# A change to a kernel

A Trainium2 kernel in Tile. Each change is traced through the code before it is run; then its result is given, and at the end why.

## The inputs

From the reference program:

~~~python
D_MODEL = 1024
BATCH = 1
SEQ = 1024
DEPTH = 1
CHUNK = 64
Q_BLOCK = 128
NORM_EPS = 1e-6
MLA_HEADS = 8
MLA_Q_RANK = 384
MLA_KV_RANK = 256
MLA_NOPE = 64
MLA_ROPE = 32
MLA_QK_DIM = MLA_NOPE + MLA_ROPE
MLA_V = 64
ROPE_THETA = 10000.0
FOX_HEADS = 8
FOX_HEAD_DIM = 64
FOX_WIDTH = FOX_HEADS * FOX_HEAD_DIM
SSM_HEADS = 16
SSM_HEAD_DIM = 64
SSM_INNER = SSM_HEADS * SSM_HEAD_DIM
SSM_GROUPS = 2
SSM_STATE = 128
SSM_CONV = 4
SSM_XBC = SSM_INNER + 2 * SSM_GROUPS * SSM_STATE
D_FF = 2816
FFN_CONV = 3
N_BRANCH = 3
MLA_OUT = MLA_HEADS * MLA_V
MLA_IN = MLA_Q_RANK + MLA_KV_RANK + MLA_ROPE
FOX_IN = 3 * FOX_WIDTH + FOX_HEADS
SSM_IN = SSM_INNER + SSM_XBC + SSM_HEADS
GATE_IN = N_BRANCH * D_MODEL
D_IN = MLA_IN + FOX_IN + SSM_IN + GATE_IN
kernel_name = "hybrid_mla_fox_ssd_gated_block"
~~~

The reference program's inputs, by name, type and shape:

~~~text
x: float32 [1, 1024, 1024]
positions: int32 [1, 1024]
norm_mix_g: float32 [1, 1024]
w_in: float32 [1, 1024, 7864]
b_gate: float32 [1, 3072]
mla_q_norm_g: float32 [1, 384]
mla_w_uq: float32 [1, 384, 768]
mla_kv_norm_g: float32 [1, 256]
mla_w_ukv: float32 [1, 256, 1024]
mla_q_gain: float32 [1, 96]
mla_k_gain: float32 [1, 96]
fox_q_gain: float32 [1, 64]
fox_k_gain: float32 [1, 64]
fox_b_f: float32 [1, 8]
ssm_conv_w: float32 [1, 4, 1536]
ssm_conv_b: float32 [1, 1536]
ssm_dt_bias: float32 [1, 16]
ssm_A_log: float32 [1, 16]
ssm_D: float32 [1, 16]
ssm_norm_g: float32 [1, 1024]
w_br_mla: float32 [1, 512, 1024]
w_br_fox: float32 [1, 512, 1024]
w_br_ssm: float32 [1, 1024, 1024]
w_out: float32 [1, 1024, 1024]
norm_ffn_g: float32 [1, 1024]
ffn_w_up: float32 [1, 1024, 5632]
ffn_conv_w: float32 [1, 3, 5632]
ffn_conv_b: float32 [1, 5632]
ffn_w_down: float32 [1, 2816, 1024]
~~~

## The kernel

This version passes the check below. Parts that the changes do not touch are left out, as marked.

~~~python
import math
from contextlib import ExitStack
import numpy as np
import concourse.bass as bass
import concourse.tile as tile
from concourse import mybir
from concourse.masks import make_identity
from concourse._compat import with_exitstack
F32 = mybir.dt.float32
F32R = mybir.dt.float32r
BF16 = mybir.dt.bfloat16
I32 = mybir.dt.int32
AF = mybir.ActivationFunctionType
ALU = mybir.AluOpType
AX = mybir.AxisListType.X
PSUM = bass.MemoryType.PSUM
DRAM = bass.MemoryType.DRAM
P = 128
D = 1024
S = 1024
NT = S // P
NK = D // P
EPS = 1e-6
MAGIC = 12582912.0
RSQRT_MAGIC = 0x5F3759DF
NEG = -1.0e30
C_Q, C_KV, C_FQ, C_F, C_Z, C_XBC, C_DT, C_G = 0, 384, 672, 2208, 2216, 3240, 4776, 4792
FF = 2816
NFF = FF // P
NFH = NFF // 2
def f32(ap):
    return ap.bitcast(F32)
@with_exitstack
def block_kernel(ctx: ExitStack, tc: tile.TileContext, x, positions, norm_mix_g, w_in, b_gate,
# ... lines 35 to 39 left out
    V, A, G, T, SY = nc.vector, nc.scalar, nc.gpsimd, nc.tensor, nc.sync
    def TP(name, bufs, **kw):
        if kw.get("space") != DRAM:
            kw["reuse_waits"] = "tile"
        return tc.tile_pool(name=name, bufs=bufs, **kw)
    cp = ctx.enter_context(TP("const", 1))
    phn = ctx.enter_context(ExitStack())
    hp = phn.enter_context(TP("hn", 1))
# ... lines 48 to 51 left out
    def const(shape, dt, name):
        return (cp if name in keep else cp2).tile(shape, dt, name=name, tag=name)
    def scratch(shape, name, dt=F32):
        return dp.tile(shape, dt, name=name, tag=name)
# ... lines 56 to 69 left out
    cp.tile([P, 8], F32, name="lead", tag="lead")
    rp0 = ctx.enter_context(TP("lead_r", 1, side="right"))
    rp0.tile([P, 24], F32, name="leadr", tag="leadr")
    ident = const([P, P], F32, "ident")
    make_identity(nc, ident)
    cp2.tile([P, 8], F32, name="lead2", tag="lead2")
    identb = const([P, P], BF16, "identb")
    G.tensor_copy(identb, ident)
    ones = const([P, P], F32, "ones")
    G.memset(ones, 1.0)
    tri = const([P, P], F32, "tri")
    G.affine_select(out=tri, in_=ones, compare_op=ALU.is_ge, fill=0.0, base=0,
                    pattern=[[1, P]], channel_multiplier=-1)
    strict = const([P, P], F32, "strict")
    G.affine_select(out=strict, in_=ones, compare_op=ALU.is_gt, fill=0.0, base=0,
                    pattern=[[-1, P]], channel_multiplier=1)
    mssd = const([P, 4, P], BF16, "mssd")
    G.memset(mssd, 0.0)
    G.affine_select(out=mssd, in_=mssd, compare_op=ALU.is_ge, fill=NEG, base=0,
                    pattern=[[0, 4], [1, P]], channel_multiplier=-1)
    mfox = const([P, P], BF16, "mfox")
    G.memset(mfox, 0.0)
    G.affine_select(out=mfox, in_=mfox, compare_op=ALU.is_ge, fill=NEG, base=0,
                    pattern=[[-1, P]], channel_multiplier=1)
    mmla = const([P, P], BF16, "mmla")
    G.memset(mmla, 0.0)
    G.memset(mmla[0:64, 64:128], NEG)
    def bcast(src, n, name, pool=None):
        t = (pool or cp2).tile([P, n], F32, name=name, tag=name, bufs=1)
        SY.dma_start(t, src.partition_broadcast(P))
        return t
    pc_g = const([P, 84], F32, "pc_g")
    pc_f1 = const([P, 88], F32, "pc_f1")
    pc_f2 = const([P, 88], F32, "pc_f2")
    pc_n = const([P, NK], F32, "pc_n")
    gq_col = const([96, 1], F32, "gq_col")
    gk_col = const([96, 1], F32, "gk_col")
    fq_col = const([P, 1], F32, "fq_col")
    fk_col = const([P, 1], F32, "fk_col")
    cnt = [0]
    def uid(s):
        cnt[0] += 1
        return f"{s}_{cnt[0]}"
    def split(h, l, src, he=None, le=None):
        he = he or A
        le = le or V
        i = A.activation(h, src, AF.Copy) if he is A else he.tensor_copy(h, src)
        return i, le.tensor_sub(l, src, f32(h))
    def rsqrt(pool, y, v, n):
        yi = pool.tile([P, n], I32, name=uid("rs_i"), tag="rs_i")
        V.tensor_single_scalar(yi, v.bitcast(I32), 1, op=ALU.logical_shift_right)
        V.tensor_scalar(y.bitcast(I32), yi, -1, RSQRT_MAGIC, op0=ALU.mult, op1=ALU.add)
        vh = pool.tile([P, n], F32, name=uid("rs_v"), tag="rs_v")
        V.tensor_scalar_mul(vh, v, -0.5)
        for _ in range(3):
            t = pool.tile([P, n], F32, name=uid("rs_t"), tag="rs_t")
# ... lines 126 to 131 left out
    def mm3(ps, lh, ll, rh, rl, nk):
        n = 3 * nk
        i = 0
        for k in range(nk):
            for a, b in ((lh, rh), (lh, rl), (ll, rh)):
                T.matmul(ps, a(k), b(k), start=(i == 0), stop=(i == n - 1))
                i += 1
    def alloc_hn():
        h = [hp.tile([P, NK, 512], F32R, name=uid("hnh"), tag=f"hnh{i}") for i in range(2)]
        l = [hp.tile([P, NK, 512], F32R, name=uid("hnl"), tag=f"hnl{i}") for i in range(2)]
        return h, l
    def norm_tile(pool, tag, spool, psp, xt, gbc, h, l, t, ptag):
        wide = t > 1
        if wide:
            xg = pool.tile([P, D], F32, name=uid("xg"), tag="xg", bufs=1)
            G.tensor_mul(xg, xt, gbc)
        xn = pool.tile([P, D], F32, name=uid("xn"), tag=tag)
        ss = spool.tile([P, 1], F32, name=uid("nss"), tag="nss")
        A.activation(xn, xt, AF.Square, accum_out=ss)
        v = spool.tile([P, 1], F32, name=uid("nv"), tag="nv")
        V.tensor_scalar(v, ss, 1.0 / D, EPS, op0=ALU.mult, op1=ALU.add)
        r = spool.tile([P, 1], F32, name=uid("nr"), tag="nr")
        rsqrt(spool, r, v, 1)
        if wide:
            A.activation(xn, xg, AF.Copy, scale=r)
        else:
            V.scalar_tensor_tensor(out=xn, in0=xt, scalar=r, in1=gbc, op0=ALU.mult, op1=ALU.mult)
        half, c0 = t // 4, (t % 4) * P
        for g in range(2):
            pt = psp.tile([P, 4, P], F32, name=uid("pt"), tag=ptag, bufs=2)
# ... lines 162 to 169 left out
    def tok(hl, t):
        half, c0 = t // 4, (t % 4) * P
        return lambda k: hl[half][:, k, c0:c0 + P]
    w_inv = w_in[0].rearrange("(k p) c -> p k c", p=P)
    small = const([P, NT, 24], F32, "small")
    pjp = ExitStack()
    psp = pjp.enter_context(TP("psb", 1, space=PSUM))
    def acc(name="acc", tag="mm"):
        return psp.tile([P, 512], F32, name=uid(name), tag=tag, bufs=4 if tag == "mm" else 2)
    def tps(shape=None):
        return psp.tile(shape or [P, 4, P], F32, name=uid("tp"), tag="tp", bufs=2)
    def rotary(rp):
        def rt():
            return rp.tile([P, NT, 16], F32, name=uid("rt"), tag="rt", bufs=8)
        def rts(a, m, b):
            o = rt()
            G.tensor_scalar(o, a, float(m), float(b), op0=ALU.mult, op1=ALU.add)
            return o
        def radd(a, b):
            o = rt()
            G.tensor_add(o, a, b)
            return o
        def rround(a, m):
            return rts(rts(a, m, MAGIC), 1.0, -MAGIC)
        pos_i = rp.tile([P, NT], I32, name="pos_i", tag="pos_i", bufs=1)
        SY.dma_start(pos_i, positions.rearrange("o (t p) -> p (o t)", p=P))
        pos_f = rp.tile([P, NT], F32, name="pos_f", tag="pos_f", bufs=1)
        tc.keep_in_program_order(G.tensor_copy(pos_f, pos_i))
        invt = rp.tile([P, 16], F32, name="invt", tag="invt", bufs=1)
# ... lines 199 to 201 left out
        ang = rt()
        G.tensor_mul(ang, pos_f.unsqueeze(2).to_broadcast([P, NT, 16]),
                     invt.unsqueeze(1).to_broadcast([P, NT, 16]))
        TWO_PI = 2.0 * math.pi
        def parts(c):
            p1 = round(c * 2.0 ** 8) / 2.0 ** 8
            p2 = round((c - p1) * 2.0 ** 19) / 2.0 ** 19
            return p1, p2, c - p1 - p2
        CP = parts(TWO_PI)
        def reduced(n, c):
            k = rround(n, c / TWO_PI)
            r = None
            for pc, p2 in zip(parts(c), CP):
                d = radd(rts(n, pc, 0.0), rts(k, -p2, 0.0))
                r = d if r is None else radd(r, d)
            return r
# ... lines 218 to 231 left out
        rc = rt()
        V.tensor_scalar(rc, r, lim, -lim, op0=ALU.min, op1=ALU.max)
        ra = rt()
        V.scalar_tensor_tensor(out=ra, in0=rc, scalar=-1.0, in1=rc, op0=ALU.mult, op1=ALU.max)
        hpi = rp.tile([P, 1], F32, name="hpi", tag="hpi", bufs=1)
        G.memset(hpi, math.pi / 2)
        A.activation(sin, rc, AF.Sin)
        A.activation(cos, ra, AF.Sin, bias=hpi, scale=-1.0)
    def columns(rp):
        pr = rp.tile([84, P], F32, name="pr_g", tag="pr", bufs=1)
# ... lines 242 to 244 left out
        pt = psp.tile([P, 84], F32, name="pcp", tag="tp", bufs=2)
        T.transpose(pt, pr, ident[0:84, 0:84])
        A.activation(pc_g, pt, AF.Copy, scale=0.5)
        for dst, srcs in ((pc_f1, (ffn_conv_w[:, 0, :], ffn_conv_w[:, 1, :])),
                          (pc_f2, (ffn_conv_w[:, 2, :], ffn_conv_b))):
            pr = rp.tile([88, P], F32, name=uid("pr_f"), tag="pr", bufs=1)
            for i, s in enumerate(srcs):
                SY.dma_start(pr[44 * i:44 * i + 44, :], s.rearrange("o (r p) -> (o r) p", p=P))
            pt = psp.tile([P, 88], F32, name=uid("pcp"), tag="tp", bufs=2)
            T.transpose(pt, pr, ident[0:88, 0:88])
            A.activation(dst, pt, AF.Copy)
        pr = rp.tile([NK, P], F32, name="pr_n", tag="prn", bufs=1)
        SY.dma_start(pr, ssm_norm_g.rearrange("o (r p) -> (o r) p", p=P))
        pt = psp.tile([P, NK], F32, name="pcn", tag="tp", bufs=2)
# ... lines 259 to 272 left out
    cos = chp.tile([P, NT, 16], F32, name="cos", tag="cos")
    sin = chp.tile([P, NT, 16], F32, name="sin", tag="sin")
    ssk = chp.tile([P, P], F32, name="ssk", tag="ssk")[:, 0:NT]
    krs = chp.tile([P, NT, 32], F32, name="krs", tag="krs")
    def four(n):
        return chp.tile([P, 4, 5, P], F32R, name=uid(n), tag=n)
# ... lines 279 to 282 left out
    with ExitStack() as p0:
# ... lines 284 to 288 left out
        def wsplit(pool, tag, shape, pieces):
            h = pool.tile(shape, F32R, name=tag + "h", tag=tag + "h", bufs=1)
            l = pool.tile(shape, F32R, name=tag + "l", tag=tag + "l", bufs=1)
            for k, c0, c1, srcs in pieces:
                raw = mp.tile([P, 1, 512], F32, name=uid("raw"), tag="raw", bufs=3)[:, 0, :]
                for a, b, src in srcs:
                    SY.dma_start(raw[:, a:b], src)
                split(h[:, k, c0:c1], l[:, k, c0:c1], raw[:, 0:c1 - c0])
            return h, l
        def load_x(t):
            xt = ap_.tile([P, D], F32, name=uid("xt"), tag="xt", bufs=3)
            SY.dma_start(xt, x[0, t * P:(t + 1) * P, :])
            xts.append(xt)
        w1h, w1l = (mp.tile([P, NK, 384], F32R, name=n, tag=n, bufs=1) for n in ("w1h", "w1l"))
        w2h, w2l = (mp.tile([P, NK, 312], F32R, name=n, tag=n, bufs=1) for n in ("w2h", "w2l"))
        def load_cols(k0, k1, c0=0, c1=672):
            if k1 <= 6:
                raw = wraw[k0 // 3][:, k0 % 3:k0 % 3 + k1 - k0, :]
            elif k1 == 7:
                raw = mp.tile([P, 1, 672], F32, name=uid("raw"), tag="sq", bufs=1)
            else:
                raw = mp.tile([P, 1, 512], F32, name=uid("raw"), tag="raw", bufs=3)[:, :, 0:c1 - c0]
            SY.dma_start(raw, w_inv[:, k0:k1, C_Q + c0:C_Q + c1])
            return k0, k1, c0, c1, raw
        def split_cols(k0, k1, c0, c1, raw):
            if c0 == 0:
                split(w1h[:, k0:k1, :], w1l[:, k0:k1, :], raw[:, :, 0:384])
            if c1 == 672:
                split(w2h[:, k0:k1, 0:288], w2l[:, k0:k1, 0:288], raw[:, :, 384 - c0:672 - c0])
# ... lines 318 to 322 left out
        rfd = mp.tile([P, NK, 24], F32, name="rfd", tag="rfd", bufs=1)
# ... lines 324 to 333 left out
        for t in range(NT):
# ... lines 335 to 347 left out
            sq = mp.tile([P, 672], F32, name=uid("sq"), tag="sq", bufs=1)
            ss = mp.tile([P, 2], F32, name=uid("ss"), tag="ss")
# ... lines 350 to 354 left out
            v = mp.tile([P, 2], F32, name=uid("v2"), tag="v2")
            V.tensor_scalar(v[:, 0:1], ss[:, 0:1], 1.0 / 384, EPS, op0=ALU.mult, op1=ALU.add)
            V.tensor_scalar(v[:, 1:2], ss[:, 1:2], 1.0 / 256, EPS, op0=ALU.mult, op1=ALU.add)
            r = mp.tile([P, 2], F32, name=uid("r2"), tag="r2")
            rsqrt(mp, r, v, 2)
            cn = mp.tile([P, 640], F32, name=uid("cn"), tag="cn", bufs=1)
# ... lines 361 to 379 left out
    def f32r_halves(w):
        return w.rearrange("p a b c -> p (a b c)")[:, 0:NK * 256].rearrange("p (k c) -> p k c", c=256)
    def load_v(h, l, c0):
        for k in range(0, NK, 2):
            raw = fvp.tile([P, 2, 256], F32, name=uid("raw"), tag="vr", bufs=2)
            SY.dma_start(raw, w_inv[:, k:k + 2, C_FQ + 1024 + c0:C_FQ + 1280 + c0])
            split(h[:, k:k + 2, :], l[:, k:k + 2, :], raw)
        return h, l
    def values(t, c0, vt):
        vh, vl = vcols[c0 // 256]
        p = acc("fxv", "mv")[:, 0:256]
        mm3(p, tok(hnh, t), tok(hnl, t), lambda k: vh[:, k, :], lambda k: vl[:, k, :], NK)
        split(vt[:, :, 0:64], vt[:, :, 64:128], p.rearrange("p (h d) -> p h d", d=64))
        SY.dma_start(fv_d[t * P:(t + 1) * P, c0 // 64:c0 // 64 + 4, :], f32(vt))
    raws = []
    def load512(c0):
        for k in range(0, NK, 2):
            if c0 == C_Z:
                raw = zrp.tile([P, 2, 512], F32, name=uid("raw"), tag="zr", bufs=4)
            else:
                raw = f32(fpl.tile([P, 2, 512], F32R, name=uid("raw"), tag=("wh", "wl")[k // 2 % 2]))
            SY.dma_start(raw, w_inv[:, k:k + 2, c0:c0 + 512])
            raws.append((k, raw))
    def heads_turn(t, qn, kn):
        for src, col, dsts in ((qn, gq_col, (q_h, q_l)), (kn, gk_col, (k_h, k_l))):
            for g in range(2):
# ... lines 406 to 408 left out
                sh = mp.tile([96, 4, P], F32R, name=uid("sh"), tag="sh")
                sl = mp.tile([96, 4, P], F32R, name=uid("sl"), tag="sl")
# ... lines 411 to 415 left out
    with ExitStack() as pm:
# ... lines 417 to 421 left out
        def rope(eng, dst, src, t, n):
            c = cos[:, t:t + 1, :].to_broadcast([P, n, 16])
            s = sin[:, t:t + 1, :].to_broadcast([P, n, 16])
            a, b = src[:, :, 0:16], src[:, :, 16:32]
            for op, o, u, w in ((eng.tensor_sub, dst[:, :, 0:16], c, s), (eng.tensor_add, dst[:, :, 16:32], s, c)):
                t1, t2 = (mp.tile([P, n, 16], F32, name=uid("rp"), tag=f"rp{i}_{n}", bufs=1) for i in (1, 2))
                eng.tensor_mul(t1, a, u)
                eng.tensor_mul(t2, b, w)
                op(o, t1, t2)
        vcols = [load_v(*(fvp.tile([P, NK, 256], F32R, name=n, tag=n) for n in ("vh", "vl")), 0)]
        for t in range(NT):
            if t == 5:
                vcols.append(load_v(*(f32r_halves(four(n)) for n in ("chA", "clA")), 256))
            qn = mp.tile([P, 8, 96], F32, name=uid("qn"), tag="qn")
            kv = mp.tile([P, 8, 64], F32, name=uid("kv"), tag="kv")
            vv = mp.tile([P, 8, P], F32R, name=uid("vv"), tag="vv", bufs=1)
# ... lines 438 to 453 left out
            sq = mp.tile([P, 8, 96], F32, name=uid("sq"), tag="sq", bufs=1)
            A.activation(sq, qn, AF.Square)
            ssq = mp.tile([P, 16], F32, name=uid("ssq"), tag="ssq")
            V.reduce_sum(ssq[:, 0:8], sq, axis=AX)
            kn = mp.tile([P, 8, 96], F32, name=uid("kn"), tag="kn")
# ... lines 459 to 461 left out
            vq = mp.tile([P, 16], F32, name=uid("vq"), tag="vq")
            V.tensor_scalar(vq, ssq, 1.0 / 96, EPS, op0=ALU.mult, op1=ALU.add)
            rq = mp.tile([P, 16], F32, name=uid("rq"), tag="rq")
# ... lines 465 to 467 left out
            qr = mp.tile([P, 8, 32], F32, name=uid("qr"), tag="qr", bufs=1)
            G.tensor_mul(qr, qn[:, :, 64:96], grq.unsqueeze(1).to_broadcast([P, 8, 32]))
            rope(G, qn[:, :, 64:96], qr, t, 8)
            krg = mp.tile([P, 1, 32], F32, name=uid("krg"), tag="krg", bufs=1)
            G.tensor_mul(krg, krs[:, t:t + 1, :], grk.unsqueeze(1))
            krr = mp.tile([P, 1, 32], F32, name=uid("krr"), tag="krr", bufs=1)
# ... lines 474 to 477 left out
        for i in range(NT + 3):
            values(i % NT, i // NT * 256, fvp.tile([P, 4, P], F32R, name=uid("fv"), tag="fv", bufs=2))
# ... lines 480 to 482 left out
        for t in range(3, NT):
            values(t, 256, zrp.tile([P, 4, P], F32R, name=uid("fv"), tag="fv", bufs=4))
# ... lines 485 to 487 left out
    def set512(n):
        return [xp.tile([P, NK, 512], F32R, name=uid(i), tag=f"{i}{n % 2}", bufs=1) for i in ("w5h", "w5l")]
    w5 = [set512(n) for n in (1, 0)][::-1]
    sets = [0]
    def split512():
        k, raw = raws.pop(0)
        if k == 0:
            sets[0] += 1
            if sets[0] > 2:
                w5.append(set512(sets[0] - 1))
        h, l = w5[sets[0] - 1]
        split(h[:, k:k + 2, :], l[:, k:k + 2, :], raw)
# ... lines 500 to 510 left out
    b24 = fp.tile([P, 24], F32, name="b24", tag="b24")
    SY.dma_start(b24[:, 0:8], fox_b_f[0].partition_broadcast(P))
    SY.dma_start(b24[:, 8:24], ssm_dt_bias[0].partition_broadcast(P))
    def ft(n, shape=(P, NT, 24), d=F32):
        return fp.tile(list(shape), d, name=n, tag=n)
# ... lines 516 to 518 left out
    def gate_sums():
        V.tensor_add(yv, small, b24.unsqueeze(1).to_broadcast([P, NT, 24]))
        V.scalar_tensor_tensor(out=yn, in0=yv, scalar=-1.0, in1=yv, op0=ALU.mult, op1=ALU.min)
# ... lines 522 to 531 left out
        V.scalar_tensor_tensor(out=q_, in0=q_, scalar=1.0, in1=s_, op0=ALU.add, op1=ALU.mult)
        V.tensor_scalar_max(mn[:, :, 8:24], yv[:, :, 8:24], 0.0)
        V.scalar_tensor_tensor(out=dt, in0=q_[:, :, 8:24], scalar=2.0, in1=mn[:, :, 8:24],
                               op0=ALU.mult, op1=ALU.add)
        V.tensor_scalar_min(mn[:, :, 0:8], yv[:, :, 0:8], 0.0)
        V.scalar_tensor_tensor(out=lf, in0=q_[:, :, 0:8], scalar=-2.0, in1=mn[:, :, 0:8],
                               op0=ALU.mult, op1=ALU.add)
# ... lines 539 to 543 left out
        V.scalar_tensor_tensor(out=dtA, in0=dt, scalar=-1.0,
                               in1=Ab.unsqueeze(1).to_broadcast([P, NT, 16]), op0=ALU.mult, op1=ALU.mult)
        dv = dtA.rearrange("p t h -> p (t h)")
        yield
        F = ft("F", (P, NT, 8))
# ... lines 549 to 555 left out
        Fh, Fl = (fpl.tile([8, S], F32R, name=n, tag="t4", bufs=4) for n in ("Fh", "Fl"))
# ... lines 557 to 565 left out
        neg = fp.tile([8, P], F32, name="neg", tag="neg")
# ... lines 567 to 588 left out
        ct = fp.tile([P, 2, P], F32R, name="ct", tag="ct")
        split(ct[:, 0, :], ct[:, 1, :], pt)
        SY.dma_start(cum_d.rearrange("a r s -> r a s"), f32(ct))
    with px:
        def down_sums(k):
            w1, w2, s12, s34 = (fpl.tile([P, 2, 512], F32, name=uid("ws"), tag="t4", bufs=4) for _ in range(4))
            for w, r in ((w1, k), (w2, k + NFH)):
                tc.keep_in_program_order(SY.dma_start(
                    w, ffn_w_down[0, r * P:r * P + P, :].rearrange("p (b c) -> p b c", b=2)))
            G.tensor_sub(s12[:, 0, :], w1[:, 1, :], w1[:, 0, :])
            G.tensor_sub(s34[:, 0, :], w2[:, 1, :], w1[:, 1, :])
            G.tensor_sub(s12[:, 1, :], w2[:, 1, :], s12[:, 0, :])
            G.tensor_sub(s34[:, 1, :], w2[:, 0, :], s12[:, 1, :])
            SY.dma_start(wsum_d[k, :, 0:2, :], s12)
            SY.dma_start(wsum_d[k, :, 2:4, :], s34)
# ... lines 604 to 606 left out
        def turned(which, t, qn):
# ... lines 608 to 611 left out
            sh = xp.tile([P, 4, P], F32R, name=uid("fsh"), tag="fsh", bufs=2)
            sl = xp.tile([P, 4, P], F32R, name=uid("fsl"), tag="fsl", bufs=2)
# ... lines 614 to 620 left out
        with tc.manual_schedule(engines={mybir.EngineType.PE, mybir.EngineType.DVE, mybir.EngineType.Activation}):
            for i, which in enumerate((3, 0, 1, 4)):
                wh, wl = w5[i]
                for t in range(NT):
# ... lines 625 to 637 left out
                    if which > 2:
                        th = xp.tile([P, 512], F32, name=uid("th"), tag="fsq")
                        A.activation(th, p, AF.Tanh, scale=0.5)
                        zt = xp.tile([P, 512], F32, name=uid("zt"), tag="fqn")
# ... lines 642 to 644 left out
                    else:
                        sq = xp.tile([P, 512], F32, name=uid("fsq"), tag="fsq")
                        A.activation(sq, p, AF.Square)
                        ss = xp.tile([P, 8], F32, name=uid("fss"), tag="fss")
                        V.reduce_sum(ss, sq.rearrange("p (h d) -> p h d", d=64), axis=AX)
                        v = xp.tile([P, 8], F32, name=uid("fv8"), tag="fv8")
                        V.tensor_scalar(v, ss, 1.0 / 64, EPS, op0=ALU.mult, op1=ALU.add)
                        r = xp.tile([P, 8], F32, name=uid("fr8"), tag="fr8")
                        rsqrt(xp, r, v, 8)
                        qn = xp.tile([P, 8, 64], F32, name=uid("fqn"), tag="fqn")
                        V.tensor_mul(qn, p.rearrange("p (h d) -> p h d", d=64),
                                     r.unsqueeze(2).to_broadcast([P, 8, 64]))
                        waiting.append((units, which, t, qn))
    pf.close()
    pjp.close()
    def load_w(pool, src, nk=NK, he=None, le=None):
        raw = pool.tile([P, nk, P], F32, name=uid("wr"), tag="wr")
        SY.dma_start(raw, src)
        h = pool.tile([P, nk, P], F32R, name=uid("wh"), tag="wh")
        l = pool.tile([P, nk, P], F32R, name=uid("wl"), tag="wl")
        split(h, l, raw, he, le)
        return h, l
# ... lines 667 to 670 left out
    def later(us, fn):
        h = [clk[0] + us, uid(""), fn]
        queue.append(h)
        return h
    def run_until(us):
        while queue:
            h = min(queue, key=lambda e: e[0])
            if h[0] > us:
                return
            queue.remove(h)
            h[2]()
    def force(h):
        if h is not None and any(e is h for e in queue):
            run_until(h[0])
    class Ring:
        def __init__(self, pool, shape, dt, tag, bufs):
            self.a = (pool, shape, dt, tag, bufs)
            self.last = []
        def get(self):
            pool, shape, dt, tag, bufs = self.a
            if len(self.last) >= bufs:
                force(self.last[-bufs][0])
            self.last.append([None])
            return pool.tile(shape, dt, name=uid(tag), tag=tag, bufs=bufs), self.last[-1]
# ... lines 695 to 697 left out
    def fill_load(c0):
        raw, rl = f_wr.get()
        SY.dma_start(raw, w_inv[:, :, c0:c0 + P])
        h, _ = f_wh.get()
        l, _ = f_wl.get()
        later(4.0, lambda: A.activation(h, raw, AF.Copy))
        rl[0] = later(5.3, lambda: V.tensor_sub(l, raw, f32(h)))
        return h, l, rl
# ... lines 706 to 708 left out
        def step(us, fn):
            h = later(t[0], fn)
            t[0] += us
            return h
        def tap(d, c0, c1):
            w = pc_g[:, 24 + 12 * (3 - d) + j:25 + 12 * (3 - d) + j]
            return lambda: V.scalar_tensor_tensor(out=a[:, c0:c1], in0=u[:, c0 - d:c1 - d], scalar=w,
                                                  in1=a[:, c0:c1], op0=ALU.mult, op1=ALU.add)
        def out(c0, c1):
            return lambda: V.scalar_tensor_tensor(out=u[:, c0:c1], in0=u[:, c0:c1], scalar=1.0, in1=a[:, c0:c1],
                                                  op0=ALU.add, op1=ALU.mult)
# ... lines 720 to 763 left out
    fill = all_fill()
    owed = [0.0]
    def advance(gen):
        c = next(gen, None)
        if c is not None:
            clk[0] += c
            run_until(clk[0])
        return c
    def merge(streams, fill_us):
        st = [[e[0], max(e[1], 0.01), 0.0, e[2] if len(e) > 2 else 0.0] for e in streams]
# ... lines 774 to 789 left out
    def load_head(pool, br, h):
        o = Head()
        o.br, o.h = br, h
        t = [pool.tile([P, S], F32R, name=uid(n), tag=n) for n in ("qk0", "qk1", "qk2", "qk3")]
# ... lines 794 to 804 left out
    def load_values(pool, o):
        o.vv = pool.tile([P, NT, P], F32R, name=uid("vv"), tag="vv")
        SY.dma_start(f32(o.vv), (v_d, fv_d)[o.br].rearrange("(t p) h c -> p t h c", p=P)[:, :, o.h, :])
    def row_chunks(i):
        n = i + 1
        if n <= 4:
            return [(0, n * P)]
        c = (n + 1) // 2 if n < 8 else 4
        return [(0, c * P), (c * P, n * P)]
# ... lines 814 to 844 left out
        def norm():
            if two:
                V.tensor_add(rs[:, 2:3], rs[:, 0:1], rs[:, 1:2])
            V.reciprocal(rs[:, 3:4], rs[:, 2:3] if two else rs[:, 0:1])
            G.tensor_scalar(p_[:, 0:n * P], p_[:, 0:n * P], rs[:, 3:4], 0.0, op0=ALU.mult, op1=ALU.add)
# ... lines 850 to 852 left out
    def scores(o, jp, pn):
        for i in (2 * jp, 2 * jp + 1):
            yield from score_row(o, i, pn)
    def values(o, jp, pn):
        po = o_acc[:, jp % 2, :]
        def pv(kp, th, tl):
            full = kp < jp
            k0, k1 = 2 * kp, 2 * kp + 1
            T.matmul(po, o.vv[:, k0, :], th[:, 0:256], start=kp == 0, stop=False)
            if full:
                T.matmul(po, o.vv[:, k1, :], th[:, 256:512], start=False, stop=False)
                T.matmul(po, o.vv[:, k1, :], tl[:, 256:512], start=False, stop=False)
            else:
                T.matmul(po[0:64, 128:256], o.vv[:, k1, 0:64], th[:, 256:384], start=False, stop=False)
                T.matmul(po[0:64, 128:256], o.vv[:, k1, 64:128], th[:, 256:384], start=False, stop=False)
                T.matmul(po[0:64, 128:256], o.vv[:, k1, 0:64], tl[:, 256:384], start=False, stop=False)
            T.matmul(po, o.vv[:, k0, :], tl[:, 0:256], start=False, stop=not full)
        def done():
            o1, l1 = a_o1.get()
            o2, l2 = a_o2.get()
            later(0.3, lambda: A.activation(o1, po[64:128, :], AF.Copy))
            o_last[jp % 2] = later(0.31, lambda: A.activation(o2, po[0:64, :], AF.Copy))
            def fin():
                V.tensor_add(o2, o2, o1)
                SY.dma_start(att_d[o.br][o.h * 64:o.h * 64 + 64, jp * 256:jp * 256 + 256], o2)
            l1[0] = l2[0] = later(2.2, fin)
        for _, rl in pn:
            force(rl[0])
        for kp in range(jp + 1):
# ... lines 882 to 891 left out
            pl[0] = later(c + 0.6, lambda th=th, tl=tl, pt=pt, off=off: V.tensor_sub(
                tl[:, :off], pt[:, :off], f32(th[:, :off])))
            pend.append((pv, kp, th, tl, pl, jp, done if kp == jp else None))
            yield c
            if len(pend) > PVLAG:
                run_pv()
                yield 0.44
    PVLAG = 2
    pend = []
    o_last = [None, None]
    def run_pv():
        pv, kp, th, tl, pl, jp, done = pend.pop(0)
        force(pl[0])
        if kp == 0:
            force(o_last[jp % 2])
        pv(kp, th, tl)
        if done is not None:
            done()
    def cost_s(jp, n=3):
        return sum(n * max(b - a, 256) / 2400 for i in (2 * jp, 2 * jp + 1) for a, b in row_chunks(i)) + 0.1
    def cost_v(jp):
        return 0.88 * jp + 0.33 + 0.39
    FILL_ATT = 1.0
    FILL_SSD = [11.0] * 8 + [11.0, 15.0]
    with ExitStack() as pt__:
        atp = pt__.enter_context(TP("atp", 2))
        psp = pt__.enter_context(TP("psa", 1, space=PSUM))
        atp_lead = atp.tile([P, 64], F32, name="lead4", tag="lead4", bufs=1)
# ... lines 920 to 926 left out
        o_acc = psp.tile([P, 2, 256], F32, name="o", tag="o")
        with tc.manual_schedule(engines={mybir.EngineType.PE, mybir.EngineType.DVE}):
# ... lines 929 to 934 left out
            for n in range(len(units) + 2):
                st, share = [], 0.0
                if n < len(units):
                    hn_, jp = units[n]
# ... lines 939 to 942 left out
                    pn = []
                    done.append((heads[hn_], jp, pn))
                    share += cost_s(jp)
                    st.append((scores(heads[hn_], jp, pn), cost_s(jp, len(heads[hn_].passes))))
                if n >= 2:
                    share += cost_v(done[n - 2][1])
                    st.append((values(*done[n - 2]), cost_v(done[n - 2][1])))
                merge(st, FILL_ATT * share)
            while pend:
                run_pv()
# ... lines 953 to 955 left out
    with ExitStack() as ps__:
# ... lines 957 to 962 left out
        for r in (0, 4):
            G.affine_select(out=ind, in_=ind, compare_op=ALU.not_equal, fill=-1.0, base=-r,
                            pattern=[[-1, 4], [0, P]], channel_multiplier=1)
        seg_r = [pool.tile([P, 4, P], F32R, name=f"segr{q}", tag=f"segr{q}", bufs=1) for q in range(4)]
        seg_l = [pool.tile([P, 4, P], F32R, name=f"segl{q}", tag=f"segl{q}", bufs=1) for q in range(2)]
        for t in seg_r:
            V.tensor_copy(t, ind)
        for t in seg_l:
            V.tensor_copy(t, ones.unsqueeze(1).to_broadcast([P, 4, P]))
        def seg_cols(c, q):
            SY.dma_start(f32(seg_r[q][8:10, :, :]), cum_d[:, 16 * c + 4 * q:16 * c + 4 * q + 4, :])
        def seg_rows(c):
            for a in range(2):
                SY.dma_start(f32(seg_l[c % 2][4 * a:4 * a + 4, :, :]),
                             cum_d[a, 16 * c:16 * c + 16, :].rearrange("(q h) s -> h q s", h=4))
        def load_bc(o, c):
            o.bc = pool.tile([P, 4, P], F32, name=uid("bc"), tag="bc", bufs=3)
            SY.dma_start(o.bc, xbc_d[8:12, :, c * P:c * P + P].rearrange("j p s -> p j s"))
        def three(ps, lh, rh):
            for i, (a, b) in enumerate(((0, 0), (0, 1), (1, 0))):
                T.matmul(ps, lh[a], rh[b], start=i == 0, stop=i == 2)
        def load_xs(o, c):
            o.xs, _ = f_t4.get()
            o.xs = o.xs.rearrange("p (j s) -> p j s", j=8)
            SY.dma_start(o.xs, xbc_d[0:8, :, c * P:c * P + P].rearrange("j p s -> p j s"))
        def hb(t, c, hs=slice(0, 16)):
            return t[:, c, hs].unsqueeze(2).to_broadcast([P, hs.stop - hs.start, 64])
        def ssd_a(o, c):
            if c + 1 < NT:
                seg_rows(c + 1)
                load_bc(obj[c + 1], c + 1)
            xT = pool.tile([P, D], F32, name=uid("xT"), tag="xT", bufs=1)
            for g in range(2):
                pt = psp.tile([P, 512], F32, name=uid("stp"), tag="ts", bufs=2)
                for j in range(4):
                    T.transpose(pt[:, j * P:j * P + P], o.xs[:, 4 * g + j, :], ident)
                A.activation(xT[:, 512 * g:512 * g + 512], pt, AF.Copy)
                yield 0.44
            if c + 1 < NT:
                load_xs(obj[c + 1], c + 1)
            xv = xT.rearrange("p (h d) -> p h d", d=64)
            o.xdt = pool.tile([P, 16, 64], F32, name=uid("xdt"), tag="xdt")
            V.tensor_mul(o.xdt, xv, hb(dt, c))
            if c > 0:
                o.ct = [pool.tile([P, 2, P], F32R, name=uid(n), tag=n, bufs=2) for n in ("cth", "ctl")]
                split(*o.ct, o.bc[:, 2:4, :])
            o.y = pool.tile([P, 16, 64], F32, name=uid("y"), tag="y", bufs=3)
            V.tensor_mul(o.y, xv, Db.unsqueeze(2).to_broadcast([P, 16, 64]))
            if c + 1 < NT:
                o.xdd = [pool.tile([P, 16, 64], F32R, name=uid(n), tag=n, bufs=1) for n in ("xddh", "xddl")]
                V.tensor_mul(xv, xv, hb(dend, c))
                split(*o.xdd, xv)
            o.E = []
            o.bT = [pool.tile([P, 2, P], F32R, name=uid(n), tag=n) for n in ("bTh", "bTl")]
            for g in range(2):
                hs = slice(8 * g, 8 * g + 8)
                pcb = psp.tile([P, 512], F32, name=uid("pcb"), tag="seg", bufs=2)
                T.matmul(pcb[:, 0:P], o.bc[:, g, :], o.bc[:, 2 + g, :], start=True, stop=True)
                cbm = pool.tile([P, P], F32, name=uid("cbm"), tag="cbm")
                T.transpose(pcb[:, P:2 * P], o.bc[:, g, :], ident)
                V.tensor_mul(cbm, pcb[:, 0:P], tri)
                split(o.bT[0][:, g, :], o.bT[1][:, g, :], pcb[:, P:2 * P])
                yield 0.33
                for q in range(2):
                    pse = psp.tile([P, 512], F32, name=uid("pse"), tag="seg", bufs=2)
                    T.matmul(pse, seg_l[c % 2][:, 2 * g + q, :], seg_r[2 * g + q].rearrange("r h i -> r (h i)"),
                             start=True, stop=False)
                    T.matmul(pse, identb, mssd.rearrange("p h i -> p (h i)"), start=False, stop=True)
                    if c + 1 < NT:
                        seg_cols(c + 1, 2 * g + q)
                    E = pool.tile([P, 4, P], F32, name=uid("E"), tag="E", bufs=8)
                    A.activation(E, pse.rearrange("p (h i) -> p h i", h=4), AF.Exp)
                    V.tensor_mul(E, E, cbm.unsqueeze(1).to_broadcast([P, 4, P]))
                    o.E.append(E)
                    yield 0.43
        def ssd_b(o, c, prev):
            zt, _ = f_t4.get()
            SY.dma_start(zt, z_d[c * P:c * P + P, :])
            for g in range(2):
                hs = slice(8 * g, 8 * g + 8)
                py = psp.tile([P, 8, 64], F32, name=uid("py"), tag="py", bufs=2)
                for q in range(2):
                    for hh in range(4):
                        T.matmul(py[:, 4 * q + hh, :], o.E[2 * g + q][:, hh, :],
                                 o.xdt[:, 8 * g + 4 * q + hh, :], start=True, stop=True)
                    if q == 0:
                        yield 0.88
                V.tensor_add(o.y[:, hs, :], o.y[:, hs, :], py)
                yield 0.88
                if prev is not None:
                    po = psp.tile([P, 512], F32, name=uid("pof"), tag="ts", bufs=2)
                    three(po, [t[:, g, :] for t in o.ct], [t[:, hs, :] for t in prev.hs])
                    tmp = pool.tile([P, 8, 64], F32, name=uid("yo"), tag="yo", bufs=1)
                    V.tensor_mul(tmp, po.rearrange("p (h d) -> p h d", d=64), hb(ea, c, hs))
                    V.tensor_add(o.y[:, hs, :], o.y[:, hs, :], tmp)
                    yield 0.69
            if c + 1 < NT:
                o.hst = prev.hst if prev else pool.tile([P, 16, 64], F32, name="hst", tag="hst", bufs=1)
                o.hs = [pool.tile([P, 16, 64], F32R, name=uid(n), tag=n, bufs=1) for n in ("hsh", "hsl")]
                for g in range(2):
                    hs = slice(8 * g, 8 * g + 8)
                    ps_ = psp.tile([P, 512], F32, name=uid("pst"), tag="ts", bufs=2)
                    three(ps_, [t[:, g, :] for t in o.bT], [t[:, hs, :] for t in o.xdd])
                    psv = ps_.rearrange("p (h d) -> p h d", d=64)
                    if prev is None:
                        V.tensor_copy(o.hst[:, hs, :], psv)
                    else:
                        V.tensor_mul(o.hst[:, hs, :], prev.hst[:, hs, :], hb(cdec, c, hs))
                        V.tensor_add(o.hst[:, hs, :], o.hst[:, hs, :], psv)
                    split(o.hs[0][:, hs, :], o.hs[1][:, hs, :], o.hst[:, hs, :])
                    yield 0.69
            yf = o.y.rearrange("p h d -> p (h d)")
            V.scalar_tensor_tensor(out=yf, in0=yf, scalar=0.5, in1=zt, op0=ALU.mult, op1=ALU.mult)
            o.yT = pool.tile([P, 8, P], F32, name=uid("yT"), tag="yT", bufs=1)
            ss = pool.tile([P, 1], F32, name=uid("yss"), tag="yss")
            A.activation(o.yT.rearrange("p j s -> p (j s)"), yf, AF.Square, accum_out=ss)
            v = pool.tile([P, 1], F32, name=uid("yv1"), tag="yv1")
            V.tensor_scalar(v, ss, 1.0 / D, EPS, op0=ALU.mult, op1=ALU.add)
            r = pool.tile([P, 1], F32, name=uid("yr1"), tag="yr1")
            rsqrt(pool, r, v, 1)
            A.activation(yf, yf, AF.Copy, scale=r)
        def ssd_c(o, c):
            yf = o.y.rearrange("p h d -> p (h d)")
            for g in range(2):
                pt = psp.tile([P, 512], F32, name=uid("stp"), tag="ts", bufs=2)
                for j in range(4):
                    T.transpose(pt[:, j * P:j * P + P], yf[:, (4 * g + j) * P:(4 * g + j + 1) * P], ident)
                A.activation(o.yT[:, 4 * g:4 * g + 4, :], pt.rearrange("p (j s) -> p j s", j=4), AF.Copy)
                yield 0.44
            SY.dma_start(ys_d[:, :, c * P:c * P + P].rearrange("j p s -> p j s"), o.yT)
        with tc.manual_schedule(engines={mybir.EngineType.PE}):
            obj = {c: Head() for c in range(NT)}
            load_bc(obj[0], 0)
            seg_rows(0)
            for q in range(4):
                seg_cols(0, q)
            load_xs(obj[0], 0)
            merge([], 10.0)
            for c in range(NT + 2):
                st = []
                if c < NT:
                    st.append((ssd_a(obj[c], c), 3.26))
                if 0 <= c - 2 < NT:
                    st.append((ssd_c(obj[c - 2], c - 2), 0.88, 0.6 if c <= NT else 0.9))
                if 0 <= c - 1 < NT:
                    st.append((ssd_b(obj[c - 1], c - 1, obj.get(c - 2)), 6.6, 0.25 if c < NT else 0.1))
                merge(st, FILL_SSD[c])
            for _ in range(4):
                if advance(fill) is None:
                    break
    mix.close()
    with ExitStack() as pe_:
        mgs = [pe_.enter_context(TP(f"mg{i}", 1)) for i in range(4)]
        mp_ = pe_.enter_context(TP("mgp", 1))
        psp = pe_.enter_context(TP("pse", 6, space=PSUM))
        merged = [mgs[j // 2].tile([P, S], F32, name=f"mg{j}", tag=f"mg{j}") for j in range(NK)]
        while advance(fill) is not None:
            pass
        run_until(clk[0] + 100.0)
        mh, ml = alloc_hn()
        for b, wsrc, nk in ((1, w_br_fox, 4), (0, w_br_mla, 4), (2, w_br_ssm, 8)):
            ah, al = [], []
            for k in range(nk):
                raw = fpl.tile([P, S], F32, name=uid("ar"), tag="t4", bufs=4)
                SY.dma_start(raw, ys_d[k] if b == 2 else att_d[b][k * P:k * P + P, :])
                h = mp_.tile([P, S], F32R, name=uid("ah"), tag="ah", bufs=8)
                l = mp_.tile([P, S], F32R, name=uid("al"), tag="al", bufs=8)
                if b == 2:
                    A.activation(h, raw, AF.Copy, scale=pc_n[:, k:k + 1])
                    V.scalar_tensor_tensor(out=l, in0=raw, scalar=pc_n[:, k:k + 1], in1=f32(h),
                                           op0=ALU.mult, op1=ALU.subtract)
                else:
                    split(h, l, raw)
                ah.append(h)
                al.append(l)
            wv = wsrc[0].rearrange("(k p) c -> p k c", p=P)
            for j in range(NK):
                wh, wl = load_w(fpl, wv[:, :, j * P:j * P + P], nk)
                g = fpl.tile([P, S], F32, name=uid("gl"), tag="t4", bufs=4)
                SY.dma_start(g, g_d[b][j])
                for half in range(2):
                    hs = slice(512 * half, 512 * half + 512)
                    ps = psp.tile([P, 512], F32, name=uid("ybr"), tag="half")
# ... lines 1146 to 1152 left out
                    if b == 2:
                        V.tensor_add(m, m, g[:, hs])
                        i0 = A.activation(mh[half][:, j, :], m, AF.Copy, scale=0.5)
                        i1 = V.scalar_tensor_tensor(out=ml[half][:, j, :], in0=m, scalar=0.5,
                                                    in1=f32(mh[half][:, j, :]), op0=ALU.mult, op1=ALU.subtract)
# ... lines 1158 to 1162 left out
    def whl():
        turn[0] += 1
        pool, bufs = (fp3, 1) if turn[0] % 3 == 0 else (fpl, 2)
        return (pool.tile([P, NK, P], F32R, name=uid(n), tag=n, bufs=bufs) for n in ("wh", "wl"))
    pt3 = ExitStack()
    t3p = pt3.enter_context(TP("t3p", 1, side="right"))
    T3f = t3p.tile([P, 4, 512], F32, name="T3f", tag="T3f")
    psp = ctx.enter_context(TP("psf", 1, space=PSUM))
    h2h, h2l = mh, ml
    def norm2(t, xt):
        xn = fpl.tile([P, D], F32, name=uid("xn"), tag="t4", bufs=4)
        ss = t3p.tile([P, 1], F32, name=uid("nss"), tag="nss", bufs=2)
        A.activation(xn, xt, AF.Square, accum_out=ss)
        v = t3p.tile([P, 1], F32, name=uid("nv"), tag="nv", bufs=2)
        V.tensor_scalar(v, ss, 1.0 / D, EPS, op0=ALU.mult, op1=ALU.add)
        r = t3p.tile([P, 1], F32, name=uid("nr"), tag="nr", bufs=2)
        rsqrt(t3p, r, v, 1)
        V.scalar_tensor_tensor(out=xn, in0=xt, scalar=r, in1=gff, op0=ALU.mult, op1=ALU.mult)
# ... lines 1181 to 1183 left out
        for g in range(2):
            pt = psp.tile([P, 4, P], F32, name=uid("pt"), tag="mm", bufs=2)
            for j in range(4):
                k = 4 * g + j
                T.transpose(pt[:, j, :], xn[:, k * P:(k + 1) * P], ident)
            pts.append(pt)
            if half == 0 or g == 1:
                hs = h2h[half][:, 4 * g:4 * g + 4, cs]
                A.activation(hs, pt, AF.Copy)
                V.tensor_sub(h2l[half][:, 4 * g:4 * g + 4, cs], pt, f32(hs))
        if half == 1:
            b12 = xrp.tile([P, 4, P], F32, name=uid("b12"), tag="b12", bufs=1)
# ... lines 1196 to 1204 left out
    def raws(i):
        out_ = []
        if i % 2 and i > 1:
            two = t3p.tile([P, 2, NK, P], F32, name=uid("wr2"), tag="T3f")
        for n, j in enumerate((i, i + NFF)):
            if i % 2 and i > 1:
                raw = two[:, n]
            else:
                raw = fpl.tile([P, NK, P], F32, name=uid("wr"), tag="wr", bufs=2)
            SY.dma_start(raw, upv[:, :, j * P:j * P + P])
            out_.append(raw)
        return out_
    def halves(raw, n=NK):
        if n == 4:
            h, l = (upb.tile([P, n, P], F32R, name=uid(t), tag=t) for t in ("h22", "l22"))
        else:
            h, l = whl()
        split(h, l, raw)
        return h, l
    def product(ps, hl, k0, rh, rl, first=True):
        n = 0
        for k in range(4):
            h, l = hl[0][:, k0 + k, :], hl[1][:, k0 + k, :]
            for a, b in ((h, rh[k]), (h, rl[k]), (l, rh[k])):
                T.matmul(ps, a, b, start=first and n == 0, stop=n == 11, skip_group_check=not first)
                n += 1
    def bank(name):
        return psp.tile([P, 512], F32, name=uid(name), tag="up", bufs=6)
    pairs = list(range(NFF))
    FIRST = 4
# ... lines 1235 to 1240 left out
    for nh in range(2):
        hl = []
        for kk in range(2):
            h, l = (ops[4 if nh else 2 * kk + i].tile([P, 4, 512], F32R, name=uid(n), tag=f"{n}{nh}{kk}")
                    for i, n in enumerate(("woh", "wol")))
            hl.append((h, l))
            for k in range(0, 4, 2):
                late = nh == 0 and kk == 1
                raw = fpl.tile([P, 2, 512], F32, name=uid("raw"), tag="t4" if late else "wr", bufs=4 if late else 2)
# ... lines 1250 to 1255 left out
                else:
                    split(h[:, k:k + 2, :], l[:, k:k + 2, :], raw)
        oh.append([hl[k // 4][0][:, k % 4, :] for k in range(NK)])
        ol.append([hl[k // 4][1][:, k % 4, :] for k in range(NK)])
    xrp = po_.enter_context(TP("x2p", 1))
# ... lines 1261 to 1263 left out
    FORDER = (1, 2, 0, 3)
    units = [(t, nh) for nh in range(2) for t in range(3)] + [(t, nh) for t in range(3, NT) for nh in range(2)]
    head = [psp.tile([P, 512], F32, name=uid("wo"), tag="up", bufs=6) for _ in range(3)]
    def wo_part(p, t, nh, k0, k1):
        th, tl = tok(mh, t), tok(ml, t)
        for k in range(k0, k1):
            for i, (a, b) in enumerate(((th(k), oh[nh][k]), (th(k), ol[nh][k]), (tl(k), oh[nh][k]))):
                T.matmul(p, a, b, start=k == 0 and i == 0, stop=k == NK - 1 and i == 2)
    for t in range(3):
        wo_part(head[t], t, 0, 0, 4)
    for t, nh in units:
        ns = slice(512 * nh, 512 * nh + 512)
        if nh == 0 and 4 <= t < 4 + FIRST:
# ... lines 1277 to 1280 left out
            else:
                raw = fpl.tile([P, NK, P], F32, name=uid("wr"), tag="t4", bufs=4)
                SY.dma_start(raw, upv[:, :, pairs[n] * P:pairs[n] * P + P])
            first[n] = halves(raw) if n < 3 else raw
        if nh == 0:
            x2r[t] = xrp.tile([P, D], F32, name=uid("x2"), tag="x2", bufs=4)
            SY.dma_start(x2r[t], x[0, t * P:(t + 1) * P, :])
        early = nh == 0 and t < 3
        p = head[t] if early else psp.tile([P, 512], F32, name=uid("wo"), tag="up", bufs=6)
# ... lines 1290 to 1295 left out
    def rows(t, k0):
        return [t[:, k0 + k, :] for k in range(4)]
# ... lines 1298 to 1300 left out
    def p1(n):
        a_[n] = bank("ua")
        product(a_[n], first[n], 0, *B11)
# ... lines 1304 to 1309 left out
    def sums(ri, rj):
        S12 = upb.tile([P, NK, P], F32, name=uid("S12"), tag="S12")
        G.tensor_add(S12[:, 0:4, :], rj[:, 0:4, :], rj[:, 4:8, :])
        G.tensor_sub(S12[:, 4:8, :], S12[:, 0:4, :], ri[:, 0:4, :])
        S34 = upb.tile([P, NK, P], F32, name=uid("S34"), tag="S34")
        G.tensor_sub(S34[:, 0:4, :], ri[:, 0:4, :], rj[:, 0:4, :])
        G.tensor_sub(S34[:, 4:8, :], ri[:, 4:8, :], S12[:, 4:8, :])
        return S12, S34
    def keep_p1(n):
        done_[n] = upb.tile([P, S], F32, name=uid("cg"), tag="cg", bufs=FIRST)
        A.activation(done_[n][:, 512:], a_[n], AF.Copy)
    def p2(n):
        product(a_[n], first[n], 4, *B21, first=False)
        A.activation(done_[n][:, 0:512], a_[n], AF.Copy)
# ... lines 1324 to 1329 left out
    cbh = cbp.tile([P, 12, 512], F32R, name="cbh", tag="cbh")
    cbl = cbp.tile([P, 12, 512], F32R, name="cbl", tag="cbl")
# ... lines 1332 to 1334 left out
    def t_split(t):
        for k in range(4):
            i = A.activation(t[0][k], tf[k], AF.Copy)
            if t is not T3:
                tc.keep_in_program_order(i)
            V.tensor_sub(t[1][k], tf[k], f32(t[0][k]))
    def t_sums(second):
        for k in range(4):
            if second:
                V.tensor_add(tf[k], tf[k], f32(B11[0][k]))
                V.tensor_add(tf[k], tf[k], f32(B11[1][k]))
            else:
                V.tensor_sub(tf[k], f32(B21[0][k]), tf[k])
                V.tensor_add(tf[k], tf[k], f32(B21[1][k]))
    def tmp(name, bufs=1):
        return upa.tile([P, 512], F32, name=uid(name), tag=name, bufs=bufs)
    def finish_pair(i, cg, cv):
        av = []
        for j, c in ((i, cg), (i + NFF, cv)):
            a = fpl.tile([P, S], F32, name=uid("fa"), tag="t4", bufs=4)
# ... lines 1355 to 1370 left out
    cv = fpl.tile([P, S], F32, name=uid("cv"), tag="t4", bufs=4)
# ... lines 1372 to 1387 left out
    for n, i in list(enumerate(pairs))[1:]:
# ... lines 1389 to 1392 left out
        else:
            hA = halves(ri)
            cg = upb.tile([P, S], F32, name=uid("cg"), tag="cg", bufs=FIRST)
# ... lines 1396 to 1425 left out
        X = tmp("X", 2)
        V.tensor_add(X, b0, e1)
        product(d0, h22, 0, *T4, first=False)
        cv = fpl.tile([P, S], F32, name=uid("cv"), tag="t4", bufs=4)
        if not early:
            A.activation(cg[:, 0:512], a0, AF.Copy)
        Y = tmp("Y")
# ... lines 1433 to 1443 left out
    def ablock(r, c, k):
        return act_d[k + NFH * c, :, 512 * r:512 * r + 512]
    EARLY, LAST = 3, 3
    dr, sp = [None], [None]
    kept = {}
    def load_step(n):
        name, k = steps[n // NFH], n % NFH
        early = n < EARLY
        if early:
            h, l = (e.rearrange("p k s -> p (k s)") for e in whl())
            raw = fpl.tile([P, S], F32, name=uid("dr"), tag="wr" if n < 2 else "t4", bufs=2 if n < 2 else 4)
        else:
            h, l = (dr[0].tile([P, S], F32R, name=uid("dr"), tag=t, bufs=5) for t in ("dh", "dl"))
            raw = dr[0].tile([P, S + 512], F32, name=uid("dr"), tag="dr", bufs=5)
        x0, w0, *x1 = (raw[:, 512 * i:512 * i + 512] for i in range(2 if early else 3))
        src = raw[:, 0:S]
        if name == "P5":
            kept[k] = sp[0].tile([P, S], F32, name=uid("sk"), tag=f"sk{k}")
# ... lines 1462 to 1486 left out
    def group(name):
        out_ = []
        for m in range(4):
            tg, bf = ("mm", 2) if m < 2 and name != "P5" else ("up", 6)
            out_.append(psp.tile([P, 512], F32, name=uid("dn"), tag=tg, bufs=bf))
        return out_
    def residual(m, r, c):
        t = ep.tile([P, 512], F32, name=uid("x2"), tag="x2", bufs=8)
        SY.dma_start(t, x2_d[4 * r + m, :, 512 * c:512 * c + 512])
        return t
    def store(t, m, r, c):
        r0 = 512 * r + m * P
        SY.dma_start(out[0, r0:r0 + P, 512 * c:512 * c + 512], t)
    X_ = [ep.tile([P, 512], F32, name=f"dX{m}", tag=f"dX{m}") for m in range(4)]
    Y_ = [ep.tile([P, 512], F32, name=f"dY{m}", tag=f"dY{m}") for m in range(4)]
# ... lines 1502 to 1552 left out
_INS = ['x', 'positions', 'norm_mix_g', 'w_in', 'b_gate', 'mla_q_norm_g', 'mla_w_uq', 'mla_kv_norm_g',
# ... lines 1554 to 1556 left out
_OUTS = [((1, 1024, 1024), 'float32')]
def kernel(**inputs):
# ... lines 1559 to 1564 left out
    for name in _INS:
        a = np.ascontiguousarray(inputs[name])
        arrays[f"in_{name}_dram"] = a
        args.append(nc.dram_tensor(f"in_{name}_dram", a.shape, _mybir.dt.from_np(a.dtype), kind="ExternalInput").ap())
    for i, (shape, dtype) in enumerate(_OUTS):
        d = _mybir.dt.from_np(np.dtype(dtype))
        args.append(nc.dram_tensor(f"out_{i}_dram", shape, d, kind="ExternalOutput").ap())
# ... lines 1572 to 1576 left out
~~~

## The check

Each version is built for the chip and then run in the instruction-level simulator with its race detector on. The run must end, and the outputs must be finite and agree with the reference within bounds. A version can fail by a data race, a semaphore race, a deadlock, NaN or inf, wrong values, a read of memory that it has not written, or a refusal by the build. The simulator fills memory that was never written with NaN and refuses most reads of bytes that still belong to an earlier tile. Tile gives a tile its slot at its first write; tiles of one tag take their slots in the order in which the code first writes them, while other ready work may be reordered; a deadlock over slots is found when the kernel is built.

## Change 1, to the kernel above

~~~diff
--- before.py
+++ after.py
@@ -83,10 +83,6 @@
     strict = const([P, P], F32, "strict")
     G.affine_select(out=strict, in_=ones, compare_op=ALU.is_gt, fill=0.0, base=0,
                     pattern=[[-1, P]], channel_multiplier=1)
-    mssd = const([P, 4, P], BF16, "mssd")
-    G.memset(mssd, 0.0)
-    G.affine_select(out=mssd, in_=mssd, compare_op=ALU.is_ge, fill=NEG, base=0,
-                    pattern=[[0, 4], [1, P]], channel_multiplier=-1)
     mfox = const([P, P], BF16, "mfox")
     G.memset(mfox, 0.0)
     G.affine_select(out=mfox, in_=mfox, compare_op=ALU.is_ge, fill=NEG, base=0,
@@ -1026,15 +1022,15 @@
                 for q in range(2):
                     pse = psp.tile([P, 512], F32, name=uid("pse"), tag="seg", bufs=2)
                     T.matmul(pse, seg_l[c % 2][:, 2 * g + q, :], seg_r[2 * g + q].rearrange("r h i -> r (h i)"),
-                             start=True, stop=False)
-                    T.matmul(pse, identb, mssd.rearrange("p h i -> p (h i)"), start=False, stop=True)
+                             start=True, stop=True)
                     if c + 1 < NT:
                         seg_cols(c + 1, 2 * g + q)
                     E = pool.tile([P, 4, P], F32, name=uid("E"), tag="E", bufs=8)
                     A.activation(E, pse.rearrange("p (h i) -> p h i", h=4), AF.Exp)
-                    V.tensor_mul(E, E, cbm.unsqueeze(1).to_broadcast([P, 4, P]))
+                    V.scalar_tensor_tensor(out=E, in0=E, scalar=1.0, in1=cbm.unsqueeze(1).to_broadcast([P, 4, P]),
+                                           op0=ALU.min, op1=ALU.mult)
                     o.E.append(E)
-                    yield 0.43
+                    yield 0.22
         def ssd_b(o, c, prev):
             zt, _ = f_t4.get()
             SY.dma_start(zt, z_d[c * P:c * P + P, :])
~~~

### Trace

1. Hunks in order.
 - Constants: the bf16 tile `mssd` [P,4,P] (1024 bytes per partition), its memset and its affine_select go.
 - `ssd_a`, PSUM tag `seg` (2 bufs): the seg matmul becomes `start=True, stop=True`; the `identb`×`mssd` matmul goes.
 - `ssd_a`, tag `E` (8 bufs): `tensor_mul` becomes `scalar_tensor_tensor` with min 1.0, then multiply by `cbm`.
 - The yield drops from 0.43 to 0.22.

2. Names. Is `mssd` still read? Apart from its own in-place affine_select, which goes too, its only printed reader was the removed matmul. The `keep` lines are left out; a leftover string there would merely not be asked for. `identb` is still allocated and written by `G.tensor_copy(identb, ident)`. Nothing new is named, and space shrinks.

3. PSUM group. `pse` is [P,512] fp32, 2048 bytes, one bank. The remaining matmul covers all 512 columns. The Trainium skill's PSUM page says that a first matmul clears the written-bits and overwrites, so no residue of an earlier `pcb` or `pse` can be added. With the second matmul gone, the Exp activation depends on the one that remains. `seg_cols(c + 1, ...)` rewrites rows 8:10 of `seg_r` after that same matmul reads them; the removed matmul never read `seg_r`, so no wait on that data is lost.

4. Does the mask survive? `tri` has pattern `[[1, P]]`, multiplier -1, is_ge: value 1 where column i >= partition j, else 0. The old `mssd` used the same predicate with fill NEG. `V.tensor_mul(cbm, pcb[:, 0:P], tri)` therefore already zeros exactly the entries that `mssd` forced to exp(-1e30)=0. At j=5, i=3, the old product was 0×0; the new one is min(E,1)×0=0.

5. Kept entries. The operands give cum_i minus cum_j: -1 in the indicator rows of `seg_r`, cum in rows 8:10. `dtA` is `dt` times -1 times `Ab`; `dt` comes through the softplus form. With positive `Ab`, cum decreases, so i >= j gives an argument <= 0 and E <= 1. On the diagonal the hi/lo parts cancel to about 0, and min trims only rounding above 1. Values stay within tolerance.

6. Masked entries with a positive argument. Could Exp overflow? A sum of dt·A over 127 steps above about 88 gives +inf; the inputs' ranges are not printed (`gate_sums` is partly left out). Then min(+inf,1)=1, and 1×0=0. Without the min, inf×0 would be NaN; here op0=min runs first. NaN would need a NaN in `pse`, whose operands are unchanged. An inf may thus exist briefly inside `E`, is clamped by the very next instruction, and never reaches `py`. The stated requirement is finite outputs; whether a transient inf is itself refused is not settled by the printed lines.

7. Operand legality. `E` and the broadcast `cbm` are SBUF fp32, both starting at partition 0, so the two-input quadrant hazard is absent. `dtA` already uses this instruction with a broadcast `in1`, and `yf` uses it with `out=in0`. E is [P,4,P], and the broadcast has the same shape. Its Vector neighbours are ordered by tracked tile dependencies.

8. Does the yield alter slots? Printed yields of `ssd_a` summed to 0.88+2×(0.33+0.86)=3.26; now 0.88+2×(0.33+0.44)=2.42 against the declared 3.26. `merge` is partly left out, but the same streams remain in one merge per c. Trip c=0 writes four E tiles; c=1 writes four more while `ssd_b(0)` reads the first four; c=2 reuses them after `ssd_b(0)` has been written out. At c=7 the last four are made, and `ssd_b(7)` reads them at c=8. Eight slots suffice under any interleaving within a merge.

9. Single-slot `xdd`: its rewrite at c waits for `ssd_b(c-1)`'s matmuls. PE work in `ssd_a(c)` never reads `xdd(c)`, and DVE and Activation are not manually ordered there, so no cycle closes. Fill work left over by slower clock progress is drained by `while advance(fill) is not None` and `run_until(clk[0] + 100.0)`. Rings call `force` before reusing a slot.

10. Weighing: no ordering, space or operand fault was found. The riskiest new value is the unmasked Exp, possibly inf, closed by `op0=ALU.min` ahead of the multiply by a zeroed `cbm`. The forecast is a pass; the remaining risk is a transient inf being rejected.

Verdict before the run: it passes the check (chance of passing: 66 in 100).

### Result

The version produced NaN or inf.

~~~text
NonfiniteError: dt.float32@pse_3794_11289_set:[[512, 128], [1, 512]]_acted has 14967 nonfinite elements, 22.83782958984375%
~~~

## Trying a fix

Step 6 found it: `pse` is the input of the `AF.Exp` activation, whose result is the refused `_acted` value. The 14967 nonfinite elements are 22.8% of [128, 512], within the masked half. The repair must bound the argument before Exp, since `op0=ALU.min` comes one instruction late.

~~~diff
--- before.py
+++ after.py
@@ -1027,7 +1027,7 @@
                         seg_cols(c + 1, 2 * g + q)
                     E = pool.tile([P, 4, P], F32, name=uid("E"), tag="E", bufs=8)
-                    A.activation(E, pse.rearrange("p (h i) -> p h i", h=4), AF.Exp)
-                    V.scalar_tensor_tensor(out=E, in0=E, scalar=1.0, in1=cbm.unsqueeze(1).to_broadcast([P, 4, P]),
-                                           op0=ALU.min, op1=ALU.mult)
+                    V.tensor_scalar_min(E, pse.rearrange("p (h i) -> p h i", h=4), 0.0)
+                    A.activation(E, E, AF.Exp)
+                    V.tensor_mul(E, E, cbm.unsqueeze(1).to_broadcast([P, 4, P]))
                     o.E.append(E)
                     yield 0.22
~~~

Every argument is now at most 0, so Exp stays at about 1 or below; masked entries become 1 times the zero in `cbm`, and kept ones lose only rounding above 0. No tile is added. VectorE now makes the first write of `E` and frees `pse`; its two `seg` slots wait only on earlier Vector reads, so no cycle is seen. The remaining risk is a second fault in the shortened yield's altered interleaving. Chance of passing: 86 in 100.

The patched version passed the check.

The run confirms that bounding the argument before Exp satisfies the check; the patched version was not run on a chip. This is a cure: no inf is formed. It gives up the fused min and multiply for one more Vector instruction, on which Exp waits. The forecast's "wait only on earlier Vector reads" is false: `split` also reads `pcb`, a `seg` tile, with `A.activation`. The shortened yield stays beside the declared 3.26.

## Why change 1 failed

The deciding rule, that a nonfinite result of an activation fails, comes from the message. Before the change `mssd` added NEG (-1.0e30) wherever i < j, so Exp gave 0 there. The min before Exp now leaves kept entries unchanged up to rounding, if `Ab` is positive; the lines that make `Ab` are left out, and the passing run agrees with it. The message gives a count and no positions, so that the inf values lie in the masked half is inferred from the same sign. On a chip (not run) the printed arithmetic gives min(inf, 1) = 1, then 1 × 0 = 0, so by the code only the checker objects.

The trace in hindsight. Step 6 reached the right place: it followed the positive arguments to "+inf" and asked whether a transient inf is refused. It then left that open as "not settled by the printed lines", and step 10 made it a residual risk. Its line "The stated requirement is finite outputs" is incomplete: the check also lists "NaN or inf" among the failures, without limiting it to the outputs.

Step 6 named the bound of about 88 but did not weigh how easily it is reached. Over 127 steps a mean dt·A of about 0.7 passes it, and the added `op0=ALU.min` with scalar 1.0 has no work on kept entries beyond rounding; it is there for large masked values.

Step 10's line "closed by `op0=ALU.min`" is false for this check: the min runs after the activation has written its result. The counts in steps 3, 4 and 8 hold: one bank, the mask predicate, yields of 3.26 and 2.42, and the slots of `E`.

To carry over. When an additive mask before an Exp is replaced by a clamp or zero multiply after it, make sure that the Exp's argument on the masked entries cannot overflow, and bound it before the Exp where it can, because the check rejects an inf in the activation's own result.
